# A change to a kernel

A Trainium2 kernel in Tile for eight cores. Each change is traced through the code before it is run; then its result is given, and at the end why.

## The inputs

From the reference program:

~~~python
D_MODEL = 1024
BATCH = 1
SEQ = 1024
DEPTH = 1
CHUNK = 64
HEAD_DIM = 64
PLE_DIM = 256
EPS = 1e-6
A_HEADS = 8
A_KV_HEADS = 2
A_GROUP = A_HEADS // A_KV_HEADS
A_WINDOW = 128
A_BAND_CHUNKS = A_WINDOW // CHUNK
A_WIDTH = A_HEADS * HEAD_DIM
A_QKV = (A_HEADS + 2 * A_KV_HEADS) * HEAD_DIM
B_HEADS = 16
B_HEAD_DIM = 64
B_WIDTH = B_HEADS * B_HEAD_DIM
B_GROUPS = 2
B_STATE = 128
B_CONV = 4
B_XBC = B_WIDTH + 2 * B_GROUPS * B_STATE
B_IN = B_WIDTH + B_XBC + B_HEADS
C_HEADS = 8
C_WIDTH = C_HEADS * HEAD_DIM
C_LEFT_CHUNKS = 8
C_BAND_CHUNKS = C_LEFT_CHUNKS + 1
C_REL_FUTURE = CHUNK - 1
C_REL_PAST = 256
C_REL_SIZE = C_REL_FUTURE + C_REL_PAST + 1
C_QKV = 3 * C_WIDTH
MIX_WIDTH = A_WIDTH + B_WIDTH + C_WIDTH
IN_WIDTH = A_QKV + B_IN + C_QKV
PEER_HEADS = 8
PEER_KEYS = 128
PEER_EXPERTS = PEER_KEYS * PEER_KEYS
PEER_KEY_DIM = 256
PEER_TOPK = 16
PEER_TOKEN_BLOCK = 128
kernel_name = "hybrid_stream_swa_ssd_chunkrel_peer"
~~~

The reference program's inputs, by name, type and shape, before any split over the cores:

~~~text
x: bfloat16 [1, 1024, 1024]
p: bfloat16 [1, 1, 1024, 256]
mix_norm: bfloat16 [1, 1024]
w_in: bfloat16 [1, 1024, 4880]
a_q_norm: bfloat16 [1, 64]
a_k_norm: bfloat16 [1, 64]
a_sinks: bfloat16 [1, 8]
a_out_norm: bfloat16 [1, 512]
b_conv_w: bfloat16 [1, 4, 1536]
b_conv_b: bfloat16 [1, 1536]
b_dt_bias: bfloat16 [1, 16]
b_a_log: bfloat16 [1, 16]
b_d: bfloat16 [1, 16]
b_out_norm: bfloat16 [1, 1024]
c_q_norm: bfloat16 [1, 64]
c_k_norm: bfloat16 [1, 64]
c_rel_bias: bfloat16 [1, 8, 320]
c_out_norm: bfloat16 [1, 512]
w_out: bfloat16 [1, 2048, 1024]
ffn_norm: bfloat16 [1, 1024]
peer_w_query: bfloat16 [1, 1024, 2048]
peer_sub_keys: bfloat16 [1, 8, 2, 128, 128]
peer_u: bfloat16 [1, 16384, 1024]
peer_v: bfloat16 [1, 16384, 1024]
ple_norm: bfloat16 [1, 1024]
ple_w_gate: bfloat16 [1, 1024, 1024]
ple_w_proj: bfloat16 [1, 256, 1024]
~~~

## The kernel

This version passes the check below. Parts that the changes do not touch are left out, as marked.

~~~python
import numpy as np
import concourse.bass as bass
from concourse import mybir
BF = mybir.dt.bfloat16
F32 = mybir.dt.float32
I32 = mybir.dt.int32
ACT = mybir.ActivationFunctionType
OP = mybir.AluOpType
AX = mybir.AxisListType
RG = [list(range(8))]
EPS = 1e-6
NEG = -30000.0
# ... lines 13 to 25 left out
def _const_tables():
    m = np.arange(128)[:, None]
    c = np.arange(128)[None, :]
    f = lambda a: np.asarray(a, np.float32) * np.ones((128, 1), np.float32)
    ident = f(m == c)
# ... lines 31 to 33 left out
    causal = f(np.where(c >= m, 0.0, NEG))
    ones = f(np.ones((128, 128)))
    blk = f((m // 64) == (c // 64))
# ... lines 37 to 41 left out
    msk0 = np.where((m >= 64) & (c < 64), NEG, 0.0)
    msk1 = np.where((m >= 64) & (c < 64), 0.0, NEG)
    c2 = np.arange(256)[None, :]
    wsel = f(c2 == 112 + m % 16)
    tabs = [ident, anti, gt, le, causal, ones, blk, sel0, sel1, iota, f(d0), f(d1), f(msk0), f(msk1), wsel[:, 0:128], wsel[:, 128:256]]
    return np.concatenate(tabs, axis=1).astype(np.float32)
def kernel(tc, ins, outs):
    nc = tc.nc
    V, S, G, T = nc.vector, nc.scalar, nc.gpsimd, nc.tensor
# ... lines 51 to 53 left out
    def dump(name, ap):
        if DUMP is not None and name in DUMP:
            d = nc.dram_tensor("dump_" + name, list(ap.shape), ap.dtype)
            nc.sync.dma_start(out=d[tuple(slice(None) for _ in ap.shape)], in_=ap)
    def bc(ap, axis, n):
        a = ap.unsqueeze(axis)
        sh = list(a.shape)
        sh[axis] = n
        return a.broadcast_to(sh)
    import contextlib
    es = contextlib.ExitStack()
    big = es.enter_context(tc.sbuf_pool(name="big", bufs=1))
    small = es.enter_context(tc.sbuf_pool(name="small", bufs=1))
    ps = es.enter_context(tc.psum_pool(name="ps", bufs=1))
    KB = 1024
    regions = {}
    def at(off, shape, dtype, name, bufs=1):
        return big.tile(shape, dtype, name=name, offset=int(off), bufs=bufs)
    class Bump:
        def __init__(self, lo, hi_):
            self.p, self.hi = lo, hi_
        def take(self, shape, dtype, bufs=1):
            n = int(np.prod(shape[1:])) * (2 if dtype == BF else 4)
            n = (n + 31) // 32 * 32
            o = self.p
            self.p += n * bufs
            assert self.p <= self.hi, (self.p, self.hi)
            return o
        def __call__(self, shape, dtype, name, bufs=1):
            return big.tile(shape, dtype, name=name, offset=self.take(shape, dtype, bufs), bufs=bufs)
        def ring(self, shape, dtype, name, bufs):
            o = self.take(shape, dtype, bufs)
            return lambda: big.tile(shape, dtype, name=name, offset=o, bufs=bufs)
    def p1(name):
# ... lines 88 to 93 stand in the diff
    G.dma_start(out=gmix[:], in_=ins["mix_norm"][0].rearrange("(k p) -> p k", p=128))
    G.dma_start(out=ctab[:].rearrange("p a b -> p (a b)"), in_=cd[:, :])
    ident, anti, gtm, lem, caus, ones, blk, sel0, sel1, iota = (ctab[:, i, :] for i in range(10))
    sels = [sel0, sel1]
    dist, amsk = ctab[:, 10:12, :], ctab[:, 12:14, :]
    eps_t = small.tile([128, 1], F32, name="eps_t")
    V.memset(eps_t[:], EPS)
    one_f = small.tile([1, 1], F32, name="one_f")
# ... lines 102 to 109 stand in the diff
    mr2 = Bump(96 * KB, 128 * KB)
    mr3 = Bump(160 * KB, 184 * KB)
    def fixed(off, shape, dtype, name, bufs):
# ... lines 113 to 119 stand in the diff
    xT = at(128 * KB, [128, 8, 1024], BF, "xT")
    wB = at(144 * KB, [128, 8, 768], BF, "wB")
    wV = at(156 * KB, [128, 8, 130], BF, "wV")
    x2 = ins["x"][0]
    wi = ins["w_in"][0].rearrange("(k p) n -> p k n", p=128)
    def ldx(k):
        nc.sync.dma_start_transpose(out=xT[:, k, :], in_=x2[:, 128 * k:128 * k + 128])
    def wslice(dst, off, n):
        nc.sync.dma_start(out=dst, in_=wi[:, :, bass.ds(off, n)])
    ldx(0)
    wslice(wB[:, :, 384:512], pid * 128 + 1792, 128)
    ldx(1)
    wslice(wB[:, :, 512:640], hi * 128 + 2816, 128)
    for k in range(2, 8):
        ldx(k)
    wslice(wB[:, :, 0:64], pid * 64, 64)
    wslice(wB[:, :, 64:128], pid * 64 + 3344, 64)
    wslice(wB[:, :, 128:192], hi * 64 + 512, 64)
    wslice(wB[:, :, 192:256], pid * 64 + 3856, 64)
    wslice(wB[:, :, 640:768], hi * 128 + 3072, 128)
    wslice(wV[:, :, 0:64], hi * 64 + 640, 64)
    wslice(wV[:, :, 64:128], pid * 64 + 4368, 64)
    wslice(wV[:, :, 128:130], pid * 2 + 3328, 2)
    def colvec(name, src, n):
        t = small.tile([128, n], BF, name=name)
        G.dma_start(out=t[:], in_=src.rearrange("(k p) -> p k", p=128))
        return t
    cw = small.tile([128, 3, 4], BF, name="cw")
    cb = small.tile([128, 3], BF, name="cb")
    cwd = ins["b_conv_w"][0].rearrange("k c -> c k")
    cbd = ins["b_conv_b"][0].rearrange("(c a) -> c a", a=1)
    for i, off in enumerate((pid * 128, hi * 128 + 1024, hi * 128 + 1280)):
        nc.sync.dma_start(out=cw[:, i, :], in_=cwd[bass.ds(off, 128), :])
        nc.sync.dma_start(out=cb[:, i:i + 1], in_=cbd[bass.ds(off, 128), :])
    wslice(wB[:, :, 256:384], pid * 128 + 768, 128)
    gq = small.tile([128, 2], BF, name="gq")
# ... lines 156 to 181 stand in the diff
    fap = fdr[:, :]
    for d in range(3):
        src = bass.AP(tensor=fap.tensor, offset=64 + 128 * d, ap=[[1, 128], [1, 128]])
# ... lines 185 to 202 stand in the diff
    nc.sync.dma_start(out=wO[64:128, :, 1, :], in_=wod[1536:2048, :].rearrange("(r p) d -> p r d", p=64))
    xown = small.tile([128, 1024], BF, name="xown")
    nc.sync.dma_start(out=xown[:], in_=x2[bass.ds(pid * 128, 128), :])
    U = ins["peer_u"][0]
    for k in range(8):
        nc.sync.dma_start_transpose(out=UT[:, k, :], in_=U[:, 128 * k:128 * k + 128])
    skT = small.tile([128, 16, 128], BF, name="skT")
# ... lines 210 to 216 stand in the diff
    raw = {}
    ssx = p2("ssx")
    xpp = p2("xpp")
    bpp = [p1("bpp%d" % n) for n in range(2)]
    def proj(o, g, n, k):
        T.matmul(o, wB[:, k, 128 * g:128 * g + 128], xT[:, k, 512 * n:512 * n + 512], start=k == 0, stop=k == 7)
    for k in range(8):
        sq = f_sq()
        S.activation(sq[:], xT[:, k, :], ACT.Square)
        V.tensor_scalar(xT[:, k, :], xT[:, k, :], gmix[:, k:k + 1], None, OP.mult)
        for n in range(2):
            proj(xpp[:, 512 * n:512 * n + 512], 3, n, k)
        for n in range(2):
            proj(bpp[n][:], 4, n, k)
        for n in range(2):
            T.matmul(ssx[:, 512 * n:512 * n + 512], onesm[:], sq[:, 512 * n:512 * n + 512], start=k == 0, stop=k == 7)
    rB = mr([128, 1024], F32, "rB")
    for n in range(2):
# ... lines 235 to 249 stand in the diff
            pp = p1("proj")
            for k in range(8):
                proj(pp[:], g, n, k)
# ... lines 253 to 258 stand in the diff
    rTp = p1("rTp")
    for j in range(8):
# ... lines 261 to 271 stand in the diff
        for j in range(nj):
            for k in range(8):
                T.matmul(vpv[:, j, :], xT[:, k, 128 * (j0 + j):128 * (j0 + j) + 128], wV[:, k, :],
                         start=k == 0, stop=k == 7)
# ... lines 276 to 307 stand in the diff
    S.activation(ta[:], ta[:], ACT.Exp)
    S.activation(ta[:], ta[:], ACT.Ln, bias=1.0)
    dt = small.tile([128, 8, 2], F32, name="dt")
    V.scalar_tensor_tensor(dt[:], dtr[:], 0.0, ta[:], OP.max, OP.add)
    av = small.tile([128, 2], F32, name="av")
    S.activation(av[:], hbf[:, 2:4], ACT.Exp)
    da = small.tile([128, 2, 8], F32, name="da")
    V.scalar_tensor_tensor(da[:].rearrange("p h c -> p c h"), dt[:], -1.0, bc(av[:], 1, 8), OP.mult, OP.mult)
    dah = small.tile([128, 2, 8], BF, name="dah")
# ... lines 317 to 349 stand in the diff
        qs = slice(q0, q0 + 128)
        lo = 0 if t > 0 else 128
        nk = min(t, 4) + 1
        k0 = 128 * (t - nk + 1)
        w = 128 * nk
        n0 = min(512, w)
        s = p2("s")
        T.matmul(s[:, 0:n0], qn[:, qs], knC[:, k0:k0 + n0], start=True, stop=False)
        if w > 512:
# ... lines 359 to 382 stand in the diff
            T.transpose(pt[:, j, :], P[:, 128 * j:128 * j + 128], ident)
        for j in range(5 + lo // 128, 7):
            T.transpose(pt[:, j, :], P[:, 128 * j:128 * j + 128], ident)
        nc1 = min(nk, 4)
# ... lines 387 to 392 stand in the diff
        OT = Obk[0][:, 256:512].bitcast(BF)
        for j in range(nk):
            T.matmul(O[:, 64:128], PT[:, j, :], VV[:, t - nk + 1 + j, 64:128], start=j == 0, stop=j == nk - 1)
        for j in range(5 + lo // 128, 7):
            T.matmul(O[:, 0:64], PT[:, j, :], VV[:, t - 6 + j, 0:64], start=j == 5 + lo // 128, stop=j == 6)
# ... lines 398 to 440 stand in the diff
                c = c0 + j
                T.matmul(stp[:, 128 * j:128 * j + 128], bt[:, c, :], xe[:, c, :, :].rearrange("p h q -> p (h q)"), start=True, stop=True)
            for j in range(nn):
                c = c0 + j
                for h in range(2):
# ... lines 446 to 455 stand in the diff
                sg = p1("sg")
                sgv = sg[:].rearrange("p (a b) -> p a b", b=128)
                T.matmul(sgv, gtm, R[:, 0, h, c0:c0 + 4, :], start=True, stop=False)
# ... lines 459 to 483 stand in the diff
                o = yd[:, 128 * c:128 * c + 128]
# ... lines 485 to 556 stand in the diff
    enc = at(48 * KB, [128, 16, 128], F32, "enc")
    enc2 = at(56 * KB, [128, 16, 128], F32, "enc2")
    rt = Bump(96 * KB, 113 * KB)
    top = rt([128, 16, 16], F32, "top")
    def query(gg):
        qp = p1("qp")
        for g in range(4):
            for k in range(8):
                T.matmul(qp[:, 128 * g:128 * g + 128], wQ[:, k, 128 * (4 * gg + g):128 * (4 * gg + g) + 128], uT[:, k, :],
                         start=k == 0, stop=k == 7)
        S.activation(qT[:, 4 * gg:4 * gg + 4, :], qp[:].rearrange("p (a b) -> p a b", b=128), ACT.Copy)
    def scores(gg):
        g0 = 4 * gg
        sp = p1("sc")
        for g in range(4):
            T.matmul(sp[:, 128 * g:128 * g + 128], qT[:, g0 + g, :], skT[:, g0 + g, :], start=True, stop=True)
        V.scalar_tensor_tensor(enc[:, g0:g0 + 4, :].bitcast(I32), sp[:].rearrange("p (a b) -> p a b", b=128).bitcast(I32),
                               -128, bc(ii[:], 1, 4), OP.bitwise_and, OP.bitwise_or)
# ... lines 575 to 588 left out
    dump("top", top[:])
    act = at(64 * KB, [128, 16, 8, 8, 16], BF, "act")
    XAv = XA[:].rearrange("p r k t -> p k r t")
    def u_block(b):
        it, half = b // 2, b % 2
        pu = ps.tile([128, 512], F32, name="pu", tag="p1", bufs=4)
# ... lines 595 to 613 left out
    for (a, na, nb) in ((0, 1, 16), (1, 1, 8), (2, 1, 5), (3, 1, 4), (4, 1, 3), (5, 3, 2), (8, 8, 1)):
        cand.append((o, na * nb, a, na, nb))
        o += na * nb
    def combos(dst, s1, s2, op):
        for (o, n, a, na, nb) in cand:
            V.tensor_tensor(dst[:, :, o:o + n].rearrange("p h (a b) -> p h a b", a=na),
                            bc(s1[:, :, a:a + na], 3, nb), bc(s2[:, :, 0:nb], 2, na), op)
    combos(cs_, tv[:, 0], tv[:, 1], OP.add)
    for h in range(8):
        V.max(b8[:, h, 0:8], cs_[:, h, :])
    V.tensor_tensor(ee[:], cs_[:], bc(b8[:, :, 0], 2, 50), OP.subtract)
    S.activation(ee[:], ee[:], ACT.Exp)
# ... lines 626 to 637 left out
    V.scalar_tensor_tensor(ee[:], w2[:], -1.0e38, ee[:], OP.is_le, OP.mult)
    zs = small.tile([128, 8], F32, name="zs")
    V.tensor_reduce(zs[:], ee[:], AX.X, OP.add)
    V.reciprocal(zs[:], zs[:])
    V.tensor_scalar(zs[:], zs[:], 1.0 + 2.0 ** -9, None, OP.mult)
    V.tensor_tensor(ee[:], ee[:], bc(zs[:], 2, 50), OP.mult)
    V.scalar_tensor_tensor(code[:], ee[:].bitcast(I32), 15, code[:], OP.logical_shift_right, OP.bitwise_or)
    V.scalar_tensor_tensor(w1[:], w2[:], -1.0e38, code[:].bitcast(F32), OP.is_le, OP.mult)
# ... lines 646 to 659 left out
    dump("ijg", ijg[:])
    ijp = p1("ijgT")
    for a in range(3):
        T.transpose(ijp[:, 128 * a:128 * a + 128], ijg[:, a, :], identf[:])
    ijT = small.tile([128, 3, 128], BF, name="ijT")
    V.tensor_copy(ijT[:], ijp[:, 0:384].rearrange("p (a b) -> p a b", a=3))
    Vs = at(32 * KB, [128, 16, 1024], BF, "Vs")
    nc.sync.dma_start(out=Vs[:], in_=ins["peer_v"][0].rearrange("(i p) d -> p i d", p=128))
    wP = at(152 * KB, [128, 2, 1024], BF, "wP")
    nc.sync.dma_start(out=wP[:], in_=ins["ple_w_proj"][0].rearrange("(k p) n -> p k n", p=128))
    pt_ = small.tile([128, 256], BF, name="pt_")
    nc.sync.dma_start(out=pt_[:], in_=ins["p"][0, 0])
    iom = at(156 * KB, [128, 128, 16], BF, "iom")
    G.tensor_copy(iom[:], bc(iota, 2, 16))
    GR = at(96 * KB, [128, 8, 8, 16, 16], BF, "GR")
    ub = NU1
    def gmul(q, i0, i1):
        av_ = act[:, i0:i1, q, :, :]
        V.tensor_tensor(av_, av_, GR[:, q].rearrange("p r i t -> p i r t")[:, i0:i1], OP.mult)
    IA = 12
    with tc.collective(replica_groups=RG, shared_outs=[GR[:]], sems=8) as cc:
        incs = []
        for g in range(8):
            Aoh = at(128 * KB, [128, 128, 16], BF, "Aoh", 2)
            Boh = at(136 * KB, [128, 128, 16], BF, "Boh", 2)
            tsl = slice(16 * g, 16 * g + 16)
            V.tensor_tensor(Aoh[:], iom[:], bc(ijT[:, 0, tsl], 1, 128), OP.is_equal)
            V.tensor_tensor(Boh[:], iom[:], bc(ijT[:, 1, tsl], 1, 128), OP.is_equal)
            V.tensor_tensor(Boh[:], Boh[:], bc(ijT[:, 2, tsl], 1, 128), OP.mult)
            for _ in range(2 if g % 2 == 0 else 1):
                u_block(ub)
                ub += 1
            Gs = at(144 * KB, [128, 128, 16], BF, "Gs", 2)
            for t0 in (0, 8):
                pg = p2("pg")
                for j in range(8):
                    T.matmul(pg[:, 128 * j:128 * j + 128], Boh[:, :, t0 + j], Aoh[:, :, t0 + j], start=True, stop=True)
                S.activation(Gs[:, :, t0:t0 + 8], pg[:].rearrange("p (t i) -> p i t", t=8), ACT.Copy)
            incs.append(cc.remote_dma_broadcast_einops(
                GR[:, g], Gs[:].rearrange("p (s i) t -> p s i t", s=8), remote_sem=cc.sems[g],
                rearrange="R p S i t -> S p R i t"))
            if g > 0:
                cc.wait_inc(cc.sems[g - 1], incs[g - 1], acquire=[GR[:, g - 1]])
        cc.wait_inc(cc.sems[7], incs[7], acquire=[GR[:, 7]])
# ... lines 704 to 709 left out
    wGt = at(160 * KB, [128, 8, 1024], BF, "wGt")
    nc.sync.dma_start(out=wGt[:], in_=ins["ple_w_gate"][0].rearrange("(k p) n -> p k n", p=128))
    pT = small.tile([128, 2, 128], BF, name="pT")
    pj = at(176 * KB, [128, 1024], BF, "pj")
    OB = at(0, [128, 8, 1024], BF, "OB")
    RR = at(16 * KB, [128, 8, 1024], BF, "RR")
    hsum = p2("hsum")
# ... lines 717 to 721 left out
    with tc.collective(replica_groups=RG, shared_outs=[RR[:]], sems=8) as cc:
        incs = []
        for q in range(8):
            gmul(q, IA, 16)
            for n in range(2):
                po = p1("po")
# ... lines 728 to 730 left out
                if n % 2:
                    S.activation(OB[:, q, 512 * n:512 * n + 512], po[:], ACT.Copy)
                else:
                    V.tensor_copy(OB[:, q, 512 * n:512 * n + 512], po[:])
            incs.append(cc.remote_dma_broadcast_einops(RR[:, q], OB[:, q], remote_sem=cc.sems[q],
                                                       rearrange="R (S t) d -> S (R t) d", sizes={"t": 16}))
            if q > 0:
                cc.wait_inc(cc.sems[q - 1], incs[q - 1], acquire=[RR[:, q - 1]])
                sums(q - 1)
            if q == 2:
                ptp = ps.tile([128, 1024], BF, name="ptp", tag="p1", bufs=4)
                for k in range(2):
                    T.transpose(ptp[:, 128 * k:128 * k + 128], pt_[:, 128 * k:128 * k + 128], ident)
                V.tensor_copy(pT[:], ptp[:, 0:256].rearrange("p (a b) -> p a b", b=128))
                for n in range(2):
                    pp = p1("pjp")
                    for k in range(2):
                        T.matmul(pp[:], pT[:, k, :], wP[:, k, 512 * n:512 * n + 512], start=k == 0, stop=k == 1)
                    S.activation(pj[:, 512 * n:512 * n + 512], pp[:], ACT.Copy)
            if q == 3:
                for k in range(8):
                    V.tensor_scalar(wGt[:, k, :], wGt[:, k, :], gple[:, k:k + 1], None, OP.mult)
        S.preload_act_table_set(NLE)
        cc.wait_inc(cc.sems[7], incs[7], acquire=[RR[:, 7]])
        sums(7)
    h2 = at(128 * KB, [128, 1024], F32, "h2")
    h2b = at(132 * KB, [128, 1024], BF, "h2b")
    scr = at(134 * KB, [128, 1024], BF, "scr")
    gT = at(136 * KB, [128, 8, 128], BF, "gT")
    s2 = small.tile([128, 2], F32, name="s2")
    s3 = small.tile([128, 1], F32, name="s3")
    for n in range(2):
        cl = slice(512 * n, 512 * n + 512)
        V.tensor_tensor(h2[:, cl], hsum[:, cl], h1[:, cl], OP.add)
        S.activation(scr[:, cl], h2[:, cl], ACT.Square, accum_out=s2[:, n:n + 1])
        V.tensor_copy(h2b[:, cl], h2[:, cl])
    dump("h2", h2[:])
    for n in range(2):
        tq = ps.tile([128, 512], BF, name="tq", tag="p1", bufs=4)
        for k in range(4):
            kk = 4 * n + k
            T.transpose(tq[:, 128 * k:128 * k + 128], h2b[:, 128 * kk:128 * kk + 128], ident)
        V.tensor_copy(gT[:, 4 * n:4 * n + 4, :], tq[:].rearrange("p (a b) -> p a b", b=128))
    V.tensor_tensor(s3[:], s2[:, 0:1], s2[:, 1:2], OP.add)
    S.activation(s3[:], s3[:], ACT.Ln, bias=eps_t[:], scale=1.0 / 1024)
    S.activation(s3[:], s3[:], ACT.Exp, scale=-0.5)
    S.preload_act_table_set("sigmoid_and_others")
    FO = at(138 * KB, [128, 2, 512], BF, "FO")
    FR = at(96 * KB, [128, 2, 8, 512], BF, "FR")
    with tc.collective(replica_groups=RG, shared_outs=[FR[:]], sems=2) as cc:
        incs = []
        for n in range(2):
            cl = slice(512 * n, 512 * n + 512)
            gp = p1("gp")
            for k in range(8):
                T.matmul(gp[:], gT[:, k, :], wGt[:, k, cl], start=k == 0, stop=k == 7)
            sg = at(140 * KB, [128, 512], F32, "sgm", 2)
            S.activation(sg[:], gp[:], ACT.Sigmoid, scale=s3[:])
            V.tensor_tensor(sg[:], sg[:], pj[:, cl], OP.mult)
            V.tensor_tensor(FO[:, n, :], sg[:], h2[:, cl], OP.add)
            incs.append(cc.remote_dma_broadcast_einops(FR[:, n], FO[:, n, :], remote_sem=cc.sems[n], repeat="R p d -> S p R d"))
        for n in range(2):
            cc.wait_inc(cc.sems[n], incs[n], acquire=[FR[:, n]])
    for n in range(2):
        nc.sync.dma_start(out=out[0, :, 512 * n:512 * n + 512].rearrange("(r p) d -> p r d", p=128), in_=FR[:, n])
    es.close()
~~~

## The check

Each version is built for the chip and then run in the instruction-level simulator with its race detector on. The run must end, and the outputs must be finite and agree with the reference within bounds. A version can fail by a data race, a semaphore race, a deadlock, NaN or inf, wrong values, a read of memory that it has not written, or a refusal by the build. The simulator fills memory that was never written with NaN and refuses most reads of bytes that still belong to an earlier tile. Tile gives a tile its slot at its first write; tiles of one tag take their slots in the order in which the code first writes them, while other ready work may be reordered; a deadlock over slots is found when the kernel is built.

## Change 1, to the kernel above

~~~diff
--- before.py
+++ after.py
@@ -88,6 +88,9 @@
         return ps.tile([128, 512], F32, name=name, tag="p1", bufs=4)
     def p2(name):
         return ps.tile([128, 1024], F32, name=name, tag="p2", bufs=2)
+    NLE = "natural_log_exp_and_others"
+    ET = mybir.EngineType
+    es.enter_context(tc.manual_schedule(engines={ET.PE, ET.DVE, ET.Activation, ET.Pool, ET.SP}))
     ctab = small.tile([128, 16, 128], BF, name="ctab")
     cd = nc.inline_tensor(_const_tables(), name="ctab_dram")
     gmix = small.tile([128, 8], BF, name="gmix")
@@ -102,8 +105,6 @@
     V.memset(one_f[:], 1.0)
     onesm = small.tile([128, 128], BF, name="onesm")
     V.memset(onesm[:], 1.0)
-    identf = small.tile([128, 128], F32, name="identf")
-    V.tensor_copy(identf[:], ident)
     UT = at(0, [128, 8, 2048], BF, "UT")
     wO = at(64 * KB, [128, 8, 2, 1024], BF, "wO")
     mr = Bump(32 * KB, 64 * KB)
@@ -113,7 +114,7 @@
         return lambda: at(off, shape, dtype, name, bufs)
     f_sq = fixed(172 * KB, [128, 1024], BF, "sq", 2)
     f_qkr = fixed(176 * KB, [128, 1024], F32, "qkr", 2)
-    f_P = mr.ring([128, 896], BF, "P", 2)
+    f_P = mr.ring([128, 912], BF, "P", 2)
     f_PT = mr.ring([128, 7, 128], BF, "PT", 2)
     f_On = mr.ring([128, 128], BF, "On", 2)
     f_t1 = mr2.ring([128, 4, 128], F32, "t1", 2)
@@ -156,26 +157,19 @@
     for col, (na, ncn) in enumerate((("a_q_norm", "c_q_norm"), ("a_k_norm", "c_k_norm"))):
         G.dma_start(out=gq[0:64, col:col + 1], in_=ins[na][0].rearrange("(p a) -> p a", a=1))
         G.dma_start(out=gq[64:128, col:col + 1], in_=ins[ncn][0].rearrange("(p a) -> p a", a=1))
-    gqf = small.tile([128, 2], F32, name="gqf")
-    V.tensor_scalar(gqf[:, 0:1], gq[:, 0:1], 0.125, None, OP.mult)
-    V.tensor_copy(gqf[:, 1:2], gq[:, 1:2])
-    cbf = small.tile([128, 3], F32, name="cbf")
-    V.tensor_copy(cbf[:], cb[:])
     hb = small.tile([128, 8], BF, name="hb")
     for i, nme in enumerate(("b_dt_bias", "b_a_log")):
         G.dma_start(out=hb[:, 2 * i:2 * i + 2], in_=ins[nme][0:1, :].broadcast_to([128, 2]))
     G.dma_start(out=hb[:, 4:5], in_=ins["a_sinks"][0:1, :].broadcast_to([128, 1]))
     for h in range(2):
         G.dma_start(out=hb[64 * h:64 * h + 64, 5:6], in_=ins["b_d"][0:1, h:h + 1].broadcast_to([64, 1]))
-    hbf = small.tile([128, 8], F32, name="hbf")
-    V.tensor_copy(hbf[:, 0:6], hb[:, 0:6])
     sl_d = nc.inline_tensor(np.array([[2.0 ** -(h + 1)] for h in range(8)], np.float32), name="slopes")
     slope = small.tile([128, 1], F32, name="slope")
     nc.sync.dma_start(out=slope[:], in_=sl_d[bass.ds(pid, 1), :].broadcast_to([128, 1]))
     fext = mr2([1, 576], BF, "fext")
-    V.memset(fext[:], 0.0)
+    G.memset(fext[:], 0.0)
     G.dma_start(out=fext[:, 128:448], in_=ins["c_rel_bias"][0])
-    V.tensor_copy(fext[:, 448:576], fext[:, 447:448].broadcast_to([1, 128]))
+    G.tensor_copy(fext[:, 448:576], fext[:, 447:448].broadcast_to([1, 128]))
     fdr = nc.dram_tensor("fdr", [1, 576], BF)
     G.dma_start(out=fdr[:, :], in_=fext[:])
     HC = mr2([128, 5, 128], BF, "HC")
@@ -185,18 +179,22 @@
         G.dma_start(out=HC[:, d, :], in_=src)
     relc = small.tile([128, 1], BF, name="relc")
     G.dma_start(out=relc[:], in_=fdr[0:1, 447:448].broadcast_to([128, 1]))
-    for d in (3, 4):
-        V.tensor_copy(HC[:, d, :], relc[:].broadcast_to([128, 128]))
-    V.memset(HC[0:64, 0, 0:64], NEG)
-    V.memset(HC[64:128, 4, 64:128], NEG)
-    BA = small.tile([128, 2, 128], BF, name="BA")
-    V.scalar_tensor_tensor(BA[:], dist, slope[:], amsk, OP.mult, OP.add)
     gffn = colvec("gffn", ins["ffn_norm"][0], 8)
     gple = colvec("gple", ins["ple_norm"][0], 8)
     gob = colvec("gob", ins["b_out_norm"][0], 8)
     goac = small.tile([128, 8], BF, name="goac")
     G.dma_start(out=goac[0:64, :], in_=ins["a_out_norm"][0].rearrange("(k p) -> p k", p=64))
     G.dma_start(out=goac[64:128, :], in_=ins["c_out_norm"][0].rearrange("(k p) -> p k", p=64))
+    for d in (3, 4):
+        G.tensor_copy(HC[:, d, :], relc[:].broadcast_to([128, 128]))
+    G.memset(HC[0:64, 0, 0:64], NEG)
+    G.memset(HC[64:128, 4, 64:128], NEG)
+    def cbuf(nm):
+        t = mr([128, 1056], BF, nm)
+        G.memset(t[:, 0:3], 0.0)
+        return t
+    xp, bp, cp = cbuf("xp"), cbuf("bp"), cbuf("cp")
+    knA, knC = (mr([128, 1024], BF, "kn%d" % j) for j in range(2))
     wod = ins["w_out"][0]
     nc.sync.dma_start(out=wO[:, :, 0, :], in_=wod[512:1536, :].rearrange("(r p) d -> p r d", p=128))
     nc.sync.dma_start(out=wO[0:64, :, 1, :], in_=wod[0:512, :].rearrange("(r p) d -> p r d", p=64))
@@ -210,7 +208,14 @@
     nc.sync.dma_start_transpose(
         out=skT[:].rearrange("p a b -> p (a b)"),
         in_=ins["peer_sub_keys"][0].rearrange("h t k d -> (h t k) d"))
-    NLE = "natural_log_exp_and_others"
+    G.memset(knA[64:128, :], 0.0)
+    G.memset(knC[0:64, :], 0.0)
+    xd = mr3([128, 8, 2, 128], BF, "xd")
+    G.memset(xd[:, :, 0, 64:128], 0.0)
+    G.memset(xd[:, :, 1, 0:64], 0.0)
+    for r in range(8):
+        G.tensor_scalar(wO[:, r, 1, :], wO[:, r, 1, :], goac[:, r:r + 1], None, OP.mult)
+        G.tensor_scalar(wO[:, r, 0, :], wO[:, r, 0, :], gob[:, r:r + 1], None, OP.mult)
     S.preload_act_table_set(NLE)
     dg = mr2([128, 12, 128], BF, "dg")
     ddg = small.tile([128, 128], BF, name="ddg")
@@ -235,15 +240,24 @@
         cl = slice(512 * n, 512 * n + 512)
         S.activation(rB[:, cl], ssx[:, cl], ACT.Ln, bias=eps_t[:], scale=1.0 / 1024)
         S.activation(rB[:, cl], rB[:, cl], ACT.Exp, scale=-0.5)
+    gqf = small.tile([128, 2], F32, name="gqf")
+    V.tensor_scalar(gqf[:, 0:1], gq[:, 0:1], 0.125, None, OP.mult)
+    V.tensor_copy(gqf[:, 1:2], gq[:, 1:2])
+    cbf = small.tile([128, 3], F32, name="cbf")
+    V.tensor_copy(cbf[:], cb[:])
+    hbf = small.tile([128, 8], F32, name="hbf")
+    V.tensor_copy(hbf[:, 0:6], hb[:, 0:6])
     for i in range(3):
         for k in range(4):
             V.tensor_scalar(dg[:, 4 * i + k, :], ident, cw[:, i, k:k + 1], None, OP.mult)
     V.tensor_scalar(ddg[:], ident, hbf[:, 5:6], None, OP.mult)
-    def cbuf(nm):
-        t = mr([128, 1056], BF, nm)
-        G.memset(t[:, 0:3], 0.0)
-        return t
-    xp, bp, cp = cbuf("xp"), cbuf("bp"), cbuf("cp")
+    BA = small.tile([128, 2, 128], BF, name="BA")
+    V.scalar_tensor_tensor(BA[:], dist, slope[:], amsk, OP.mult, OP.add)
+    sinkc = small.tile([128, 1], BF, name="sinkc")
+    V.tensor_copy(sinkc[:], hb[:, 4:5])
+    identf = small.tile([128, 128], F32, name="identf")
+    V.tensor_copy(identf[:], ident)
+    qk_off = mr.p
     QQ, KK, zz = (mr([128, 1024], BF, nm) for nm in ("QQ", "KK", "zz"))
     def pgroup(dst, off, g):
         for n in range(2):
@@ -253,6 +267,7 @@
             V.tensor_tensor(dst[:, off + 512 * n:off + 512 * n + 512], pp[:], rB[:, 512 * n:512 * n + 512], OP.mult)
     for n in range(2):
         V.tensor_tensor(xp[:, 3 + 512 * n:515 + 512 * n], xpp[:, 512 * n:512 * n + 512], rB[:, 512 * n:512 * n + 512], OP.mult)
+    for n in range(2):
         V.tensor_tensor(bp[:, 3 + 512 * n:515 + 512 * n], bpp[n][:], rB[:, 512 * n:512 * n + 512], OP.mult)
     pgroup(QQ, 0, 0)
     pgroup(KK, 0, 1)
@@ -261,11 +276,28 @@
         T.matmul(rTp[:, j:j + 1], rB[0:1, 128 * j:128 * j + 128], one_f[:], start=True, stop=True)
     rT = small.tile([128, 8], F32, name="rT")
     V.tensor_copy(rT[:], rTp[:, 0:8])
-    pgroup(cp, 3, 5)
-    dump("QQ", QQ[:])
+    def qknorm(i, src):
+        sq = f_sq()
+        sp = p2("qks")
+        rr = f_qkr()
+        for n in range(2):
+            cl = slice(512 * n, 512 * n + 512)
+            V.tensor_tensor(sq[:, cl], src[:, cl], src[:, cl], OP.mult)
+            T.matmul(sp[:, cl], blk, sq[:, cl], start=True, stop=True)
+            S.activation(rr[:, cl], sp[:, cl], ACT.Ln, bias=eps_t[:], scale=1.0 / 64)
+            S.activation(rr[:, cl], rr[:, cl], ACT.Exp, scale=-0.5)
+        for n in range(2):
+            cl = slice(512 * n, 512 * n + 512)
+            if i == 0:
+                V.scalar_tensor_tensor(qn[:, cl], src[:, cl], gqf[:, i:i + 1], rr[:, cl], OP.mult, OP.mult)
+            else:
+                for j, t in enumerate((knA, knC)):
+                    hp = slice(64 * j, 64 * j + 64)
+                    V.scalar_tensor_tensor(t[hp, cl], src[hp, cl], gqf[hp, 1:2], rr[hp, cl], OP.mult, OP.mult)
+    qn = mr([128, 1024], BF, "qn")
     VV = mr([128, 8, 128], BF, "VV")
     dtr = small.tile([128, 8, 2], F32, name="dtr")
-    for j0 in (0, 3, 6):
+    def vproj(j0):
         nj = min(3, 8 - j0)
         vp = p1("vp")
         vpv = vp[:, 0:390].rearrange("p (a b) -> p a b", a=3)
@@ -276,32 +308,12 @@
         rbc = rT[:, j0:j0 + nj]
         V.tensor_tensor(VV[:, j0:j0 + nj, :], vpv[:, 0:nj, 0:128], bc(rbc, 2, 128), OP.mult)
         V.tensor_tensor(dtr[:, j0:j0 + nj, :], vpv[:, 0:nj, 128:130], bc(rbc, 2, 2), OP.mult)
+    vproj(0)
+    qknorm(0, QQ)
+    vproj(3)
+    qknorm(1, KK)
+    vproj(6)
     V.tensor_tensor(dtr[:], dtr[:], bc(hbf[:, 0:2], 1, 8), OP.add)
-    qk = []
-    for i, src in enumerate((QQ, KK)):
-        sq = f_sq()
-        V.tensor_tensor(sq[:], src[:], src[:], OP.mult)
-        sp = p2("qks")
-        rr = f_qkr()
-        if i == 0:
-            t = mr([128, 1024], BF, "qn")
-        else:
-            t = [mr([128, 1024], BF, "kn%d" % j) for j in range(2)]
-            G.memset(t[0][64:128, :], 0.0)
-            G.memset(t[1][0:64, :], 0.0)
-        for n in range(2):
-            cl = slice(512 * n, 512 * n + 512)
-            T.matmul(sp[:, cl], blk, sq[:, cl], start=True, stop=True)
-            S.activation(rr[:, cl], sp[:, cl], ACT.Ln, bias=eps_t[:], scale=1.0 / 64)
-            S.activation(rr[:, cl], rr[:, cl], ACT.Exp, scale=-0.5)
-            if i == 0:
-                V.scalar_tensor_tensor(t[:, cl], src[:, cl], gqf[:, i:i + 1], rr[:, cl], OP.mult, OP.mult)
-            else:
-                for j in range(2):
-                    hp = slice(64 * j, 64 * j + 64)
-                    V.scalar_tensor_tensor(t[j][hp, cl], src[hp, cl], gqf[hp, 1:2], rr[hp, cl], OP.mult, OP.mult)
-        qk.append(t)
-    qn, (knA, knC) = qk
     ta = small.tile([128, 8, 2], F32, name="ta")
     V.tensor_scalar(ta[:], dtr[:], -1.0, None, OP.mult)
     V.tensor_tensor(ta[:], dtr[:], ta[:], OP.min)
@@ -317,33 +329,17 @@
     dal = small.tile([128, 2, 8], BF, name="dal")
     V.tensor_copy(dah[:], da[:])
     V.tensor_tensor(dal[:], da[:], dah[:], OP.subtract)
-    dump("dt", dt[:])
-    pgroup(zz, 0, 2)
-    wQ = at(128 * KB, [128, 8, 2048], BF, "wQ")
-    nc.sync.dma_start(out=wQ[:], in_=ins["peer_w_query"][0].rearrange("(k p) n -> p k n", p=128))
-    Y = mr2([128, 8, 2, 128], BF, "Y")
-    sil = []
-    for i, src in enumerate((xp, bp, cp)):
-        t = mr2([128, 1024], BF, "sil%d" % i)
-        for n in range(2):
-            cpz = p1("conv")
-            for k in range(4):
-                T.matmul(cpz[:], dg[:, 4 * i + k, :], src[:, 512 * n + k:512 * n + k + 512],
-                         start=k == 0, stop=k == 3)
-            S.activation(t[:, 512 * n:512 * n + 512], cpz[:], ACT.Silu, bias=cbf[:, i:i + 1])
-        sil.append(t)
-    X, Bm, Cm = sil
-    sz = mr2([128, 1024], BF, "sz")
-    S.activation(sz[:], zz[:], ACT.Silu)
-    S.preload_act_table_set(NLE)
-    dump("X", X[:])
+    pgroup(cp, 3, 5)
+    R = mr3([128, 2, 2, 8, 128], BF, "Rhl")
+    for h in range(2):
+        for l, d_ in enumerate((dah, dal)):
+            G.tensor_tensor(R[:, l, h], bc(lem, 1, 8), bc(d_[:, h, :], 2, 128), OP.mult)
+    YA = mr2([128, 8, 128], BF, "YA")
+    YB = mr2([128, 8, 128], BF, "YB")
     nmA = small.tile([128, 8], F32, name="nmA")
     nmC = small.tile([128, 8], F32, name="nmC")
-    esk = small.tile([128, 8], F32, name="esk")
     z2 = small.tile([128, 8, 2], F32, name="z2")
     rz = small.tile([128, 8, 2], F32, name="rz")
-    nsk = small.tile([128, 1], F32, name="nsk")
-    V.tensor_scalar(nsk[:], hbf[:, 4:5], -1.0, None, OP.mult)
     Obk = {}
     def attn1(t):
         q0 = 128 * t
@@ -359,24 +355,21 @@
             T.matmul(s[:, 512:w], qn[:, qs], knC[:, k0 + 512:k0 + w], start=True, stop=False)
         for j in range(nk):
             T.matmul(s[:, 128 * j:128 * j + 128], HC[:, nk - 1 - j, :], anti, start=False, stop=j == min(3, nk - 1))
+        T.matmul(s[:, 640 + lo:896], qn[:, qs], knA[:, q0 - 128 + lo:q0 + 128], start=w <= 512, stop=False)
+        T.matmul(s[:, 896:897], ident, sinkc[:], start=False, stop=False)
         if t > 0:
-            T.matmul(s[:, 640:768], BA[:, 1, :], ident, start=w <= 512, stop=False)
-        T.matmul(s[:, 768:896], BA[:, 0, :], ident, start=t == 0, stop=False)
-        T.matmul(s[:, 640 + lo:896], qn[:, qs], knA[:, q0 - 128 + lo:q0 + 128], start=False, stop=True)
+            T.matmul(s[:, 640:768], BA[:, 1, :], ident, start=False, stop=False)
+        T.matmul(s[:, 768:896], BA[:, 0, :], ident, start=False, stop=True)
         V.tensor_reduce(nmC[:, t:t + 1], s[:, 0:w], AX.X, OP.max, negate=True)
-        mA = small.tile([128, 1], F32, name="mA", tag="mA", bufs=3)
-        V.tensor_reduce(mA[:], s[:, 640 + lo:896], AX.X, OP.max, negate=True)
-        V.tensor_tensor(nmA[:, t:t + 1], mA[:], nsk[:], OP.min)
+        V.tensor_reduce(nmA[:, t:t + 1], s[:, 640 + lo:897], AX.X, OP.max, negate=True)
         P = f_P()
         S.activation(P[:, 0:w], s[:, 0:w], ACT.Exp, bias=nmC[:, t:t + 1], accum_out=z2[:, t, 1:2])
-        S.activation(P[:, 640 + lo:896], s[:, 640 + lo:896], ACT.Exp, bias=nmA[:, t:t + 1], accum_out=z2[:, t, 0:1])
-        S.activation(esk[:, t:t + 1], nmA[:, t:t + 1], ACT.Exp, bias=hbf[:, 4:5])
-        V.tensor_tensor(z2[:, t, 0:1], z2[:, t, 0:1], esk[:, t:t + 1], OP.add)
-        V.reciprocal(rz[:, t, :], z2[:, t, :])
+        S.activation(P[:, 640 + lo:897], s[:, 640 + lo:897], ACT.Exp, bias=nmA[:, t:t + 1], accum_out=z2[:, t, 0:1])
         return P
     def attn2(t, P):
         lo = 0 if t > 0 else 128
         nk = min(t, 4) + 1
+        V.reciprocal(rz[:, t, :], z2[:, t, :])
         pt = ps.tile([128, 7, 128], BF, name="pt", tag="p1", bufs=4)
         PT = f_PT()
         for j in range(nk):
@@ -387,6 +380,10 @@
         S.activation(PT[:, 0:nc1, :], pt[:, 0:nc1, :], ACT.Copy)
         c0 = 4 if nk > 4 else 5 + lo // 128
         V.tensor_copy(PT[:, c0:7, :], pt[:, c0:7, :])
+        return PT
+    def attn3(t, PT):
+        lo = 0 if t > 0 else 128
+        nk = min(t, 4) + 1
         if t % 2 == 0:
             Obk[0] = p1("O")
         O = Obk[0][:, 128 * (t % 2):128 * (t % 2) + 128]
@@ -398,43 +395,49 @@
         On = f_On()
         V.tensor_scalar(On[:, 0:64], O[:, 0:64], rz[:, t, 0:1], None, OP.mult)
         V.tensor_scalar(On[:, 64:128], O[:, 64:128], rz[:, t, 1:2], None, OP.mult)
+        return On, OT
+    def attn4(t, On, OT):
         T.transpose(OT[:, 128 * (t % 2):128 * (t % 2) + 128], On[:], ident)
         if t % 2 == 1:
-            S.activation(Y[:, t - 1:t + 1, 1, :], OT[:, 0:256].rearrange("p (a b) -> p a b", a=2), ACT.Copy)
+            S.activation(YA[:, t - 1:t + 1, :], OT[:, 0:256].rearrange("p (a b) -> p a b", a=2), ACT.Copy)
+    def conv(i, src, t):
+        for n in range(2):
+            cpz = p1("conv")
+            for k in range(4):
+                T.matmul(cpz[:], dg[:, 4 * i + k, :], src[:, 512 * n + k:512 * n + k + 512],
+                         start=k == 0, stop=k == 3)
+            S.activation(t[:, 512 * n:512 * n + 512], cpz[:], ACT.Silu, bias=cbf[:, i:i + 1])
+    X, Bm, Cm = (mr2([128, 1024], BF, "sil%d" % i) for i in range(3))
+    sz = mr2([128, 1024], BF, "sz")
+    dte = small.tile([128, 2, 2, 8], F32, name="dte")
+    bt = mr2([128, 8, 128], BF, "bt")
+    St = mr2([128, 8, 128], F32, "St")
+    Sb = mr2([128, 8, 128], BF, "Sb")
+    dec = mr3([128, 2, 8, 128], BF, "dec")
+    Ee = mr3([128, 8, 128], BF, "Ee")
+    xe = mr3([128, 8, 2, 64], BF, "xe")
     def bsteps():
-        btp = ps.tile([128, 1024], BF, name="btp", tag="p1", bufs=4)
-        for c in range(8):
-            T.transpose(btp[:, 128 * c:128 * c + 128], Bm[:, 128 * c:128 * c + 128], ident)
-        bt = mr2([128, 8, 128], BF, "bt")
-        V.tensor_copy(bt[:], btp[:].rearrange("p (a b) -> p a b", b=128))
         tot = p1("tot")
         T.matmul(tot[:, 0:16], gtm, dah[:].rearrange("p h c -> p (h c)"), start=True, stop=False)
         T.matmul(tot[:, 0:16], gtm, dal[:].rearrange("p h c -> p (h c)"), start=False, stop=True)
         T.matmul(tot[:, 16:32], ones, dah[:].rearrange("p h c -> p (h c)"), start=True, stop=False)
         T.matmul(tot[:, 16:32], ones, dal[:].rearrange("p h c -> p (h c)"), start=False, stop=True)
-        dte = small.tile([128, 2, 2, 8], F32, name="dte")
         S.activation(dte[:].rearrange("p a h c -> p (a h c)"), tot[:, 0:32], ACT.Exp)
-        R = mr3([128, 2, 2, 8, 128], BF, "Rhl")
-        yield
-        for h in range(2):
-            for c in range(8):
-                V.tensor_scalar(R[:, 0, h, c, :], lem, da[:, h, c:c + 1], None, OP.mult)
-                V.tensor_scalar(R[:, 1, h, c, :], lem, dal[:, h, c:c + 1], None, OP.mult)
         xtp = ps.tile([128, 1024], BF, name="xtp", tag="p1", bufs=4)
         for c in range(8):
             T.transpose(xtp[:, 128 * c:128 * c + 128], X[:, 128 * c:128 * c + 128], ident)
+        btp = ps.tile([128, 1024], BF, name="btp", tag="p1", bufs=4)
+        for c in range(8):
+            T.transpose(btp[:, 128 * c:128 * c + 128], Bm[:, 128 * c:128 * c + 128], ident)
         xtv = xtp[:].rearrange("p (c h q) -> p c h q", c=8, h=2)
-        xd = mr3([128, 8, 2, 128], BF, "xd")
-        G.memset(xd[:, :, 0, 64:128], 0.0)
-        G.memset(xd[:, :, 1, 0:64], 0.0)
-        xe = mr3([128, 8, 2, 64], BF, "xe")
         for h in range(2):
             V.tensor_tensor(xd[:, :, h, 64 * h:64 * h + 64], xtv[:, :, h, :], bc(dt[:, :, h], 2, 64), OP.mult)
+        S.activation(bt[:], btp[:].rearrange("p (a b) -> p a b", b=128), ACT.Copy)
+        for h in range(2):
             V.tensor_tensor(xe[:, :, h, :], xd[:, :, h, 64 * h:64 * h + 64], bc(dte[:, 0, h, :], 2, 64), OP.mult)
         yield
-        St = mr2([128, 8, 128], F32, "St")
-        Sb = mr2([128, 8, 128], BF, "Sb")
         V.memset(St[:, 0, :], 0.0)
+        stps = []
         for c0, nn in ((0, 4), (4, 3)):
             stp = p1("stp")
             for j in range(nn):
@@ -446,10 +449,8 @@
                     hs = slice(64 * h, 64 * h + 64)
                     V.scalar_tensor_tensor(St[:, c + 1, hs], St[:, c, hs], dte[:, 1, h, c:c + 1],
                                            stp[:, 128 * j + 64 * h:128 * j + 64 * h + 64], OP.mult, OP.add)
-        G.tensor_copy(Sb[:], St[:])
-        yield
-        dec = mr3([128, 2, 8, 128], BF, "dec")
-        Ee = mr3([128, 8, 128], BF, "Ee")
+            yield
+        S.activation(Sb[:, 1:8, :], St[:, 1:8, :], ACT.Copy)
         MT = mr3([128, 2, 8, 128], BF, "MT")
         for c0 in (0, 4):
             for h in range(2):
@@ -459,25 +460,29 @@
                 T.matmul(sgv, gtm, R[:, 1, h, c0:c0 + 4, :], start=False, stop=False)
                 T.matmul(sgv, ident, bc(caus, 1, 4), start=False, stop=True)
                 S.activation(dec[:, h, c0:c0 + 4, :], sgv, ACT.Exp)
-            ep = p1("ep")
-            epv = ep[:].rearrange("p (a b) -> p a b", b=128)
-            for i, (h, l) in enumerate(((0, 0), (0, 1), (1, 0), (1, 1))):
-                T.matmul(epv, sels[h], R[:, l, h, c0:c0 + 4, :], start=i == 0, stop=i == 3)
-            S.activation(Ee[:, c0:c0 + 4, :], epv, ACT.Exp)
-            yield
             cbp = p1("cbp")
             for c in range(4):
                 cs = slice(128 * (c0 + c), 128 * (c0 + c) + 128)
                 T.matmul(cbp[:, 128 * c:128 * c + 128], Bm[:, cs], Cm[:, cs], start=True, stop=True)
             for h in range(2):
                 V.tensor_tensor(MT[:, h, c0:c0 + 4, :], cbp[:].rearrange("p (a b) -> p a b", b=128), dec[:, h, c0:c0 + 4, :], OP.mult)
-            yd = p1("yd")
+            yield
+            ep = p1("ep")
+            epv = ep[:].rearrange("p (a b) -> p a b", b=128)
+            for i, (h, l) in enumerate(((0, 0), (0, 1), (1, 0), (1, 1))):
+                T.matmul(epv, sels[h], R[:, l, h, c0:c0 + 4, :], start=i == 0, stop=i == 3)
+            S.activation(Ee[:, c0:c0 + 4, :], epv, ACT.Exp)
             yo = p1("yo")
             for c in range(4):
                 cc_ = c0 + c
                 cs = slice(128 * cc_, 128 * cc_ + 128)
                 if cc_ > 0:
                     T.matmul(yo[:, 128 * c:128 * c + 128], Sb[:, cc_, :], Cm[:, cs], start=True, stop=True)
+            t1 = f_t1()
+            a0 = 1 if c0 == 0 else 0
+            V.tensor_tensor(t1[:, a0:4, :], yo[:].rearrange("p (a b) -> p a b", b=128)[:, a0:4, :], Ee[:, c0 + a0:c0 + 4, :], OP.mult)
+            yield
+            yd = p1("yd")
             for c in range(4):
                 cc_ = c0 + c
                 cs = slice(128 * cc_, 128 * cc_ + 128)
@@ -485,72 +490,99 @@
                 T.matmul(o, ddg[:], X[:, cs], start=True, stop=False)
                 T.matmul(o, xd[:, cc_, 0, :], MT[:, 0, cc_, :], start=False, stop=False)
                 T.matmul(o, xd[:, cc_, 1, :], MT[:, 1, cc_, :], start=False, stop=True)
-            t1 = f_t1()
             ydv = yd[:].rearrange("p (a b) -> p a b", b=128)
-            a0 = 1 if c0 == 0 else 0
             if a0:
                 V.tensor_copy(t1[:, 0, :], ydv[:, 0, :])
-            V.tensor_tensor(t1[:, a0:4, :], yo[:].rearrange("p (a b) -> p a b", b=128)[:, a0:4, :], Ee[:, c0 + a0:c0 + 4, :], OP.mult)
             V.tensor_tensor(t1[:, a0:4, :], t1[:, a0:4, :], ydv[:, a0:4, :], OP.add)
-            V.tensor_tensor(Y[:, c0:c0 + 4, 0, :], t1[:], sz[:].rearrange("p (a b) -> p a b", b=128)[:, c0:c0 + 4, :], OP.mult)
+            V.tensor_tensor(YB[:, c0:c0 + 4, :], t1[:], sz[:].rearrange("p (a b) -> p a b", b=128)[:, c0:c0 + 4, :], OP.mult)
             yield
-        for r in range(8):
-            V.tensor_scalar(wO[:, r, 0, :], wO[:, r, 0, :], gob[:, r:r + 1], None, OP.mult)
-            V.tensor_scalar(wO[:, r, 1, :], wO[:, r, 1, :], goac[:, r:r + 1], None, OP.mult)
     bs = bsteps()
-    Pp = attn1(0)
-    for t in range(8):
-        Pn = attn1(t + 1) if t < 7 else None
-        attn2(t, Pp)
-        Pp = Pn
-        next(bs, None)
-    for _ in bs:
-        pass
-    dump("Y", Y[:])
-    ET = mybir.EngineType
-    ms = es.enter_context(tc.manual_schedule(engines={ET.PE, ET.DVE, ET.Activation, ET.Pool}))
-    YR = at(32 * KB, [128, 8, 2, 128], BF, "YR")
-    with tc.collective(replica_groups=RG, shared_outs=[YR[:]], sems=1) as cc:
-        inc = cc.remote_dma_broadcast_einops(YR[:], Y[:], remote_sem=cc.sems[0], rearrange="R p S g t -> S p R g t")
-        cc.wait_inc(cc.sems[0], inc, acquire=[YR[:]])
+    st = {}
+    def step(t):
+        if t + 1 < 8:
+            st["P", t + 1] = attn1(t + 1)
+        if t - 1 >= 0:
+            attn4(t - 1, *st["O", t - 1])
+        PT = attn2(t, st["P", t])
+        st["PT"] = PT
+    def step3(t):
+        st["O", t] = attn3(t, st["PT"])
+    st["P", 0] = attn1(0)
+    conv_at = {}
+    step(0)
+    pgroup(zz, 0, 2)
+    step3(0)
+    step(1)
+    conv(0, xp, X)
+    conv(1, bp, Bm)
+    conv(2, cp, Cm)
+    S.activation(sz[:], zz[:], ACT.Silu)
     S.preload_act_table_set(NLE)
-    ysq = at(36 * KB, [128, 8, 2, 128], BF, "ysq")
-    V.tensor_tensor(ysq[:], YR[:], YR[:], OP.mult)
-    ns = p1("ns")
-    for g in range(2):
-        for r in range(8):
-            T.matmul(ns[:, 128 * g:128 * g + 128], ones if g == 0 else blk, ysq[:, r, g, :], start=r == 0, stop=r == 7)
+    step3(1)
+    wQ = at(128 * KB, [128, 8, 2048], BF, "wQ")
+    nc.sync.dma_start(out=wQ[:], in_=ins["peer_w_query"][0].rearrange("(k p) n -> p k n", p=128))
+    YRB = at(qk_off, [128, 8, 128], BF, "YRB")
+    YRA = at(qk_off + 2 * KB, [128, 8, 128], BF, "YRA")
+    ysq = at(36 * KB, [128, 2, 8, 128], BF, "ysq")
+    yn = at(40 * KB, [128, 2, 8, 128], BF, "yn")
     rs = small.tile([128, 2, 128], F32, name="rs")
-    S.activation(rs[:, 0, :], ns[:, 0:128], ACT.Ln, bias=eps_t[:], scale=1.0 / 1024)
-    S.activation(rs[:, 1, :], ns[:, 128:256], ACT.Ln, bias=eps_t[:], scale=1.0 / 512)
-    S.activation(rs[:], rs[:], ACT.Exp, scale=-0.5)
-    yn = at(40 * KB, [128, 8, 256], BF, "yn")
-    ho = p2("ho")
-    for r in range(8):
-        V.tensor_tensor(yn[:, r, :], YR[:, r].rearrange("p g t -> p (g t)"), rs[:].rearrange("p g t -> p (g t)"), OP.mult)
-    for i in range(16):
-        for n in range(2):
-            r, g = i // 2, i % 2
-            T.matmul(ho[:, 512 * n:512 * n + 512], yn[:, r, 128 * g:128 * g + 128], wO[:, r, g, 512 * n:512 * n + 512],
-                     start=i == 0, stop=i == 15)
     h1 = small.tile([128, 1024], F32, name="h1")
-    V.tensor_tensor(h1[:], ho[:], xown[:], OP.add)
-    dump("h1", h1[:])
-    ss = small.tile([128, 1], F32, name="ss", tag="ss", bufs=2)
+    s1 = small.tile([128, 2], F32, name="s1")
+    ss = small.tile([128, 1], F32, name="ss")
     hn = at(176 * KB, [128, 1024], BF, "hn")
     uT = at(178 * KB, [128, 8, 128], BF, "uT")
-    S.activation(hn[:], h1[:], ACT.Square, accum_out=ss[:])
+    def ynorm(g, YR):
+        V.tensor_tensor(ysq[:, g], YR[:], YR[:], OP.mult)
+        ns = p1("ns")
+        for r in range(8):
+            T.matmul(ns[:, 0:128], ones if g == 0 else blk, ysq[:, g, r, :], start=r == 0, stop=r == 7)
+        S.activation(rs[:, g, :], ns[:, 0:128], ACT.Ln, bias=eps_t[:], scale=1.0 / (1024 if g == 0 else 512))
+        S.activation(rs[:, g, :], rs[:, g, :], ACT.Exp, scale=-0.5)
+        for r in range(0, 8, 2):
+            V.tensor_tensor(yn[:, g, r:r + 2, :], YR[:, r:r + 2, :], bc(rs[:, g, :], 1, 2), OP.mult)
+    with tc.collective(replica_groups=RG, shared_outs=[YRB[:], YRA[:]], sems=2) as cc:
+        for t in range(2, 8):
+            step(t)
+            next(bs, None)
+            step3(t)
+            next(bs, None)
+        incb = cc.remote_dma_broadcast_einops(YRB[:], YB[:], remote_sem=cc.sems[0], rearrange="R p S t -> S p R t")
+        attn4(7, *st["O", 7])
+        inca = cc.remote_dma_broadcast_einops(YRA[:], YA[:], remote_sem=cc.sems[1], rearrange="R p S t -> S p R t")
+        cc.wait_inc(cc.sems[0], incb, acquire=[YRB[:]])
+        ho = p2("ho")
+        ynorm(0, YRB)
+        for r in range(8):
+            for n in range(2):
+                T.matmul(ho[:, 512 * n:512 * n + 512], yn[:, 0, r, :], wO[:, r, 0, 512 * n:512 * n + 512], start=r == 0, stop=False)
+        cc.wait_inc(cc.sems[1], inca, acquire=[YRA[:]])
+    ynorm(1, YRA)
+    for n in range(2):
+        cl = slice(512 * n, 512 * n + 512)
+        for r in range(8):
+            T.matmul(ho[:, cl], yn[:, 1, r, :], wO[:, r, 1, cl], start=False, stop=r == 7)
+        V.tensor_tensor(h1[:, cl], ho[:, cl], xown[:, cl], OP.add)
+        S.activation(hn[:, cl], h1[:, cl], ACT.Square, accum_out=s1[:, n:n + 1])
+    V.tensor_tensor(ss[:], s1[:, 0:1], s1[:, 1:2], OP.add)
     S.activation(ss[:], ss[:], ACT.Ln, bias=eps_t[:], scale=1.0 / 1024)
     S.activation(ss[:], ss[:], ACT.Exp, scale=-0.5)
-    V.tensor_scalar(hn[:], h1[:], ss[:], None, OP.mult)
-    tp = ps.tile([128, 1024], BF, name="tp", tag="p1", bufs=4)
-    for k in range(8):
-        T.transpose(tp[:, 128 * k:128 * k + 128], hn[:, 128 * k:128 * k + 128], ident)
-    V.tensor_tensor(uT[:], tp[:].rearrange("p (a b) -> p a b", b=128), bc(gffn[:], 2, 128), OP.mult)
+    dump("h1", h1[:])
     XA = at(160 * KB, [128, 8, 8, 128], BF, "XA")
-    with tc.collective(replica_groups=RG, shared_outs=[XA[:]], sems=1) as cc:
-        inc = cc.remote_dma_broadcast_einops(XA[:], uT[:], remote_sem=cc.sems[0], repeat="R p k t -> S p R k t")
-        cc.wait_inc(cc.sems[0], inc, acquire=[XA[:]])
+    with tc.collective(replica_groups=RG, shared_outs=[XA[:]], sems=2) as cc:
+        incs = []
+        for n in range(2):
+            cl = slice(512 * n, 512 * n + 512)
+            ks = slice(4 * n, 4 * n + 4)
+            V.tensor_scalar(hn[:, cl], h1[:, cl], ss[:], None, OP.mult)
+        for n in range(2):
+            ks = slice(4 * n, 4 * n + 4)
+            tp = ps.tile([128, 512], BF, name="tp", tag="p1", bufs=4)
+            for k in range(4):
+                T.transpose(tp[:, 128 * k:128 * k + 128], hn[:, 512 * n + 128 * k:512 * n + 128 * k + 128], ident)
+            V.tensor_tensor(uT[:, ks, :], tp[:].rearrange("p (a b) -> p a b", b=128), bc(gffn[:, ks], 2, 128), OP.mult)
+            incs.append(cc.remote_dma_broadcast_einops(XA[:, :, ks, :], uT[:, ks, :], remote_sem=cc.sems[n], repeat="R p k t -> S p R k t"))
+        for n in range(2):
+            cc.wait_inc(cc.sems[n], incs[n], acquire=[XA[:, :, 4 * n:4 * n + 4, :]])
     ii = small.tile([128, 128], I32, name="ii")
     G.iota(ii[:], [[1, 128]], base=0, channel_multiplier=0)
     qT = at(44 * KB, [128, 16, 128], BF, "qT")
~~~

### Trace

1. Diff in order.
   - `manual_schedule` moves to the top and gains SP. `identf`, `gqf`, `cbf`, `hbf`, `BA` move later.
   - `f_P` widens to 912. `fext` and `HC` fills go to Pool.
   - `cbuf`, `knA`/`knC`, the `xd` zeros and the `wO` scaling are hoisted, the `wO` scaling onto Pool.
   - `sinkc` and `qk_off` are new. `qknorm`/`vproj` interleave. `R` is made on Pool from `dah`, `dal`.
   - `Y` splits into `YA`, `YB`. The sink becomes column 896 of `s`. Attention splits into attn1 to attn4, and `bsteps` has new yields.
   - The Y collective has two semaphores and opens before t=2. The XA collective has two semaphores.

2. Space in `mr`, bytes from 32768: P 2×1824=3648; PT 3584 (7232); On 512 (7744); xp, bp, cp 3×2112 (14080); knA, knC (18176); rB 4096 (22272); QQ, KK, zz (28416); qn (30464); VV (32512). The limit is 32768, so 256 bytes remain. `mr3`: xd 4096, R 8192, dec 4096, Ee 2048, xe 2048, MT 4096 give 24576, exactly 24 KiB, and the assertion uses `<=`. `mr2`: t1 4096, fext 1152, HC 1280, dg 3072, YA+YB 4096, three sil 6144, sz 2048, bt 2048, St 4096, Sb 2048: 30080 of 32768. All fit.

3. Do fixed offsets collide out of order, now that every engine keeps program order?
   - `xd` at 160–164 KiB and `R` at 164–172 KiB lie below `f_sq` (172). `dec`, `Ee`, `xe`, `MT` lie over `sq` and `qkr`, but are first written in `bsteps`, after both `qknorm` calls.
   - `wQ` (128–160 KiB) overlays xT, wB, wV. Its DMA follows `pgroup(zz, 0, 2)` and `vproj(6)`, the last readers.
   - `ysq` at 36864–40960 covers PT, On and the front of xp; `yn` at 40960–45056 covers xp, bp, cp. Both are written after `attn4(7, ...)`. `hn` and `uT` overlay Ee and xe after the last use of either.
   No first write precedes an old tile's last access.

4. Can a peer write YRB or YRA while the old bytes are in use? `qk_off` is 32768+22272=55040. YRB takes exactly QQ's 2048 bytes and YRA takes KK's. Their last readers are in `qknorm(0, QQ)` and `qknorm(1, KK)`, long before the collective opens; zz and qn start above. `shared_outs=[YRB[:], YRA[:]]` declares both. `enc` (49152–57344) and `enc2` come after both acquires.

5. PSUM tag p1, four slots. The new long-lived tile is O: first written in `step3(0)`, last touched in `attn4(1)` inside `step(2)`. Between them come pt(1) and six conv tiles. Would a strict rotation give the third of those O's slot? It would, but slots come from the free pool. The passing code confirms it: O(4), cbp, yd, yo, pt(5) put a fourth tile behind a live O, and O's next matmul depended on pt(5). So three slots turn over. pt, conv, tot, xtp, btp, stp, sg, cbp, ep, yo and yd are each consumed before their section yields, and yo's reader is ahead of yd. In-order PE therefore always waits on readers already emitted.

6. Tag p2, two slots: ssx and xpp are read before qks. Then s(0), s(1); s(2) needs only s(0)'s Exp reads, which are emitted in `attn1(0)`. ho follows s(7). No cycle.

7. The accumulation bits of `s`.
   - t=0: w=128, lo=128. knA writes 768:896 with `start=w <= 512`, True, clearing bank 1. The sink matmul into 896:897 with start False finds its bit clear and overwrites; BA then adds on 768:896.
   - t=3: w=512, again start True on 640:896; sink overwrites, both BA add.
   - t=4..7: w=640. `s[:, 512:w]` has start True and clears bank 1; knA with start False overwrites 640:896, sink overwrites 896.
   The Trainium skill's PSUM page says a matmul without `first_mm` adds where the bit is set and overwrites where clear, and that the clear covers the bank; this sequence obeys it. No later start hits bank 1.

8. Sink arithmetic: ident transposed times `sinkc` gives the sink per partition. The maximum over `640 + lo:897` includes it, and Exp's accumulator gives the denominator that `esk` used to add. P has 912 columns, so 897 is in bounds; transposes stop at 896.

9. O's bank: attn3(0) finishes two sequential groups, attn4(0) transposes into OT, then attn3(1) starts. A start clears bits but not data, so OT's first block survives until attn4(1) copies it. `st["O", t - 1]` exists at each `step(t)`. PT is used before the next step rewrites it.

10. Generator trips: yields are 1 after xe, 2 for stp, 3 per c0, nine in all. Twelve `next` calls are made for t=2..7, so YB is complete before its broadcast. YA's last block is copied in attn4(7), before `inca`.

11. Unwritten bytes? `Sb[:, 0]` is never written, but yo skips `cc_ == 0`. yo columns 0:128 at c0=0 are skipped by a0=1, and `t1[:, 0]` comes from yd. knA and knC halves have Pool zeros plus V writes. `xp` reaches 1027, and conv's last read ends at 512+3+512=1027. `hbf` is written before `ddg`, dtr and `av`; `gqf` before qknorm; `BA` and `sinkc` before attn1.

12. Pool operands are all SBUF, so the ban on PSUM holds. `R[:, l, h]` is [128,8,128] against matching broadcasts, and a 0/1 `lem` times `dah` equals the rounded product stored before. `wO` scaling has a bf16 column scalar; the Trainium skill does not say which scalar dtypes the Pool engine takes, which leaves some doubt. `goac` and `gob` are loaded above it.

13. Tail: ho keeps its two banks open across the second wait, while `ns` sits in another tile. Starts are at r=0, g=0 only; stops at r=7, g=1. XA halves are `[128,8,4,128]` against uT's `[128,4,128]`, each with its own semaphore and acquire. The removed name `ms` has no visible reader; the left-out lines are not judged.

14. Weighing: no certain fault appears. The riskiest new access is the start-False sink write at column 896, closed by the bank-wide clear from `start=w <= 512` or from `s[:, 512:w]`. Next are the O slot held across the convs and the Pool scaling of `wO`. The forecast is a pass.

Verdict before the run: it passes the check (chance of passing: 76 in 100).

### Result

The version passed the check.

## Why change 1 passed

A near version deadlocked:

~~~text
concourse.bass_interp.DeadlockException: Deadlock detected!
Tile btp_743 (needed by I-744, InstMatmult from kernel.py::430) is waiting for a slot of tag 'p1' of pool 'ps' (bufs=4); all of that tag's slots are held by O_611, pt_719, tot_728, xtp_734.
Tile P_713 (needed by I-714, InstActivation from kernel.py::365) is waiting for a slot of tag 'offset=32768 bytes=1824 bufs=2 align_bytes=32' of pool 'big' (bufs=2); live tiles on the bytes of that tag's free slots: YRA_689, YRB_688.
If the tiles on a line above must be live at the same time, raise bufs= for their tag or give some of them another tag.
[cut]
~~~

From that version to this one:

~~~diff
--- before.py
+++ after.py
@@ -258,4 +258,5 @@
     identf = small.tile([128, 128], F32, name="identf")
     V.tensor_copy(identf[:], ident)
+    qk_off = mr.p
     QQ, KK, zz = (mr([128, 1024], BF, nm) for nm in ("QQ", "KK", "zz"))
     def pgroup(dst, off, g):
@@ -521,6 +522,6 @@
     wQ = at(128 * KB, [128, 8, 2048], BF, "wQ")
     nc.sync.dma_start(out=wQ[:], in_=ins["peer_w_query"][0].rearrange("(k p) n -> p k n", p=128))
-    YRB = at(32 * KB, [128, 8, 128], BF, "YRB")
-    YRA = at(34 * KB, [128, 8, 128], BF, "YRA")
+    YRB = at(qk_off, [128, 8, 128], BF, "YRB")
+    YRA = at(qk_off + 2 * KB, [128, 8, 128], BF, "YRA")
     ysq = at(36 * KB, [128, 2, 8, 128], BF, "ysq")
     yn = at(40 * KB, [128, 2, 8, 128], BF, "yn")
~~~

The place that could break is where `YRB` and `YRA` lie. `shared_outs=[YRB[:], YRA[:]]` opens the collective before `for t in range(2, 8)`, and that loop still allocates `P` and `PT` from the rings at the bottom of `mr`.

In the near version the outputs stood at `32 * KB` and `34 * KB`, bytes 32768 to 36864. The `P` ring covers 32768 to 36416 (two slots of 1824). Its message says `P_713` waits for that ring's slot with "live tiles on the bytes of that tag's free slots: YRA_689, YRB_688". The outputs are released only after `ynorm` has read them, and `ynorm` needs attention steps that need `P`: a cycle. `P_713` is likely the `P` of `attn1(3)`, the first in the loop. The full 'p1' list follows from it: Activation, in program order, stands at P's Exp, and `O_611`'s last reader is likely queued behind it.

Here `qk_off = mr.p` gives 55040, so the outputs take the bytes of `QQ` and `KK`, last read in `qknorm`, before the collective opens. No tile allocated inside it uses those bytes before `ynorm`. That live tiles block a slot on shared bytes comes from the message; the placement comes from the code. The deadlock was found while building, so nothing reached a chip.

The trace in hindsight. Step 4 decided it: 55040 recounts, `YRB` and `YRA` fall exactly on `QQ` and `KK`, and their last readers precede the collective. It asked about peers' writes rather than about a ring needing the bytes while the outputs are live, but the same lines close both. 

The result settles step 12's doubt about bf16 scalars on Pool for the build and simulator only. It also agrees with step 5's assumption that p1 slots "come from the free pool", which rested on the earlier passing code. Step 13 left unseen readers of `ms` unjudged, and the build met none. Step 14 named the sink column as riskiest; the near run failed at the output placement instead.

To carry over. When a collective is opened earlier around work that still allocates tiles, compare the byte range of each `shared_outs` buffer with every ring that still allocates a tile inside it, and require that the outputs lie only on bytes whose tiles are already dead or reach their last use without waiting for the collective, and that no later tile needs before the outputs are read.
